# A change to a kernel

A Trainium2 kernel in raw Bass. Each change is traced through the code before it is run; then its result is given, and at the end why.

## The inputs

From the reference program:

~~~python
D_MODEL = 1024
BATCH = 1
SEQ = 256
DEPTH = 2
HEAD_DIM = 64
HEADS_PER_GROUP = 8
DILATION_GROUPS = ((128, 1), (512, 4), (2048, 16))
N_GROUPS = len(DILATION_GROUPS)
ATTN_WIDTH = N_GROUPS * HEADS_PER_GROUP * HEAD_DIM
ATTN_OUT_WIDTH = HEADS_PER_GROUP * HEAD_DIM
CONV_CH = D_MODEL
CONV_WIDTH = 31
D_FF = ((8 * D_MODEL // 3 + 255) // 256) * 256
IN_WIDTH = 3 * ATTN_WIDTH + 2 * CONV_CH + 2 * D_MODEL
ROPE_THETA = 10000.0
Q_BLOCK = 128
EPS = 1e-6
NEG = -1e30
MIX_WIDTH = D_MODEL
FOURIER_WIDTH = MIX_WIDTH // 2
N_HEADS = (MIX_WIDTH - FOURIER_WIDTH) // HEAD_DIM
N_KV_HEADS = 2
KV_GROUP = N_HEADS // N_KV_HEADS
WINDOW = 128
BLOCK = 128
D_FF_2 = 2816
CONV_WIDTH_2 = 3
Q_COLS = N_HEADS * HEAD_DIM
KV_COLS = N_KV_HEADS * HEAD_DIM
IN_COLS = FOURIER_WIDTH + Q_COLS + 2 * KV_COLS
_drawn_inputs = setup_inputs
def setup_inputs(seed=0):
    out = dict(first_inputs(seed))
    for name, value in second_inputs(seed + 1).items():
        if name != "x":
            out[name + "_2"] = value
    return out
def setup_inputs(seed=0):
    import zlib
    import numpy as np
    out = dict(_drawn_inputs(seed))
    spreads = {}
    factors = {'ffn1_norm': 3.976,
     'mix_norm': 4.738,
     'q_norm': 8.0,
     'k_norm': 8.0,
     'conv_ln_g': 3.813,
     'conv_ln_b': 3.227,
     'ffn2_norm': 4.735,
     'norm1_2': 3.7,
     'b_fourier_2': 3.787,
     'q_norm_2': 8.0,
     'k_norm_2': 8.0,
     'sink_2': 8.0,
     'g_fourier_out_2': 6.17,
     'g_attn_out_2': 5.374,
     'norm2_2': 5.554,
     'conv_b_2': 5.508}
    for name, (base, spread) in spreads.items():
        noise = np.random.default_rng([zlib.crc32(name.encode()), seed]).standard_normal(out[name].shape)
        drawn = base * np.exp(spread * noise) if base else spread * noise
        out[name] = __import__('jax').numpy.asarray(drawn.astype(out[name].dtype))
    for name, factor in factors.items():
        out[name] = (out[name] * factor).astype(out[name].dtype)
    return out
~~~

## The kernel

This version passes the check below. Parts that the changes do not touch are left out, as marked.

~~~python
import math
import numpy as np
import concourse.bass as bass
from concourse import mybir
F32 = mybir.dt.float32
F32R = mybir.dt.float32r
ALU = mybir.AluOpType
ACT = mybir.ActivationFunctionType
AX = mybir.AxisListType
P = 128
D = 1024
S = 256
KT = D // P
# ... lines 14 to 17 left out
HD = 64
HEADS = 8
GROUPS = 3
TAPS = 31
# ... lines 22 to 31 stand in the diff
V0 = QK0 + 12
GATE0 = V0 + 6
PROJ0 = GATE0 + 8
WOUT0 = PROJ0 + 12
# ... lines 36 to 47 left out
P1 = {}
P2 = {}
def _columns(table, spec):
    at = 0
# ... lines 52 to 55 left out
NP1 = _columns(P1, [("ffn1", 8), ("mix", 8), ("ffn2", 8), ("final", 8), ("glu_b", 16), ("qk_b", 24),
                    ("gate_b", 16), ("qk_g", 6), ("conv_w", 8 * TAPS), ("conv_b", 8), ("ln_g", 8),
                    ("ln_b", 8), ("proj_b", 8)])
NP2 = _columns(P2, [("norm1", 8), ("q_g", 1), ("k_g", 1), ("sink", 8), ("four_b", 4), ("four_g", 4),
# ... lines 60 to 66 stand in the diff
    return c in (B_K, B_V, B_SEQ) or B_WO0 <= c < B_FFN0
class Count:
    def __init__(self, start):
        self.n = dict(start)
        self.loops = []
        self.followed = set()
    def at(self, name, ahead=0):
        v = self.n.get(name, 0) + ahead
        for reg, per in self.loops:
            if per.get(name, 0):
                v = reg * per[name] + v
        return v
    def up(self, name, k=1):
        self.n[name] = self.n.get(name, 0) + k
        self.followed.add(name)
        return self.at(name)
    def enter(self, reg, per):
        self.loops.append((reg, per))
        before = dict(self.n), self.followed
        self.followed = set()
        return before
    def leave(self, before, times):
        _, per = self.loops.pop()
        before, outer = before
# ... lines 91 to 99 left out
PER_FFN2 = dict(_FFN_LOOP, tap0=2, conv3=2, link=2)
def _stream(chunks):
    return dict(hi=chunks, lo=chunks, pe=chunks, slot=chunks, load0=16 * chunks // 3,
                load1=16 * chunks // 3, load2=16 * chunks // 3)
def _ffns(n):
    return dict(half=n * (PAIRS - 1), up=n * JT, silu=n * JT, prod=n * JT, hidhi=n * JT, hid=n * JT, zero=n,
# ... lines 106 to 115 stand in the diff
    es=8, uhi=2, uh=2, ghi=4, g=4, fhi=2, f=2, yf=2, fsq=2, fstat=1, fstd=1, ysum=1, ystd=1, yn=1, mf=2,
    ya=2, yt=1, mixhi=4, mixh=4, tap0=JT, conv3=JT, link=1 + 2 + 1 + 1 + 2 * 3 + 16 + 16 + 1 + 1 + JT)
# ... lines 118 to 124 stand in the diff
def build(nc, d):
    sem = {n: nc.alloc_semaphore("s_" + n) for n in Semaphores.NAMES}
    load = [nc.alloc_semaphore(f"s_load{i}") for i in range(SLOTS)]
    state = {"at": -(-nc.sbuf_base // 64) * 64}
    def sb(name, shape, dt, at=None):
        size = int(np.prod(shape[1:])) * 4
        if at is None:
            at = state["at"]
            state["at"] += -(-size // 64) * 64
        return nc.alloc_sbuf_tensor_at(name, shape, dt, offset=at)
# ... lines 135 to 141 left out
    const = sb("const", [P, C["mask1"]], F32)
    eps = const[:, C["eps"]:C["eps"] + 1]
    ident_r = sb("ident_r", [P, P], F32R)
# ... lines 145 to 150 stand in the diff
    at_a = state["at"]
    qk = sb("qk", [P, 24, S], F32)
    s_hi = sb("s_hi", [P, KT, S], F32R, at_a)
    s_lo = sb("s_lo", [P, KT, S], F32R, at_a + KT * S * 4)
    at_v = state["at"]
    v_sb = sb("v", [P, 2, GROUPS * 512], F32)
# ... lines 157 to 162 left out
    at_u = state["at"]
    upad = sb("upad", [P, KT, UPW], F32)
    yt_hi = sb("yt_hi", [P, 4, S], F32R, at_u)
    yt_lo = sb("yt_lo", [P, 4, S], F32R, at_u + 4096)
    cv = sb("cv", [P, KT, S], F32)
# ... lines 168 to 173 stand in the diff
    qn = sb("qn", [P, 2, 2, S], F32)
# ... lines 175 to 180 stand in the diff
    f_hi = sb("f_hi", [P, 4, S], F32R, at_a)
    f_lo = sb("f_lo", [P, 4, S], F32R, at_a + 4096)
    qk2 = sb("qk2", [P, 5, S], F32, at_a + 8192)
# ... lines 184 to 186 left out
    g_hi = sb("g_hi", [P, 2, 2, 512], F32R, at_u)
    g_lo = sb("g_lo", [P, 2, 2, 512], F32R, at_u + 8192)
    yf = sb("yf", [P, 4, S], F32, at_u + 16384)
    mask2_in = sb("mask2_in", [P, 2 * S], F32, at_u + 16384)
    ysq = sb("ysq", [P, 4, S], F32, at_u + 20480)
    ya = sb("ya", [P, 4, S], F32, at_u + 24576)
    assert at_u + 28672 <= at_t
    bank = [nc.alloc_psum_tensor(f"bank{i}", [P, 512], F32) for i in range(8)]
    ident = const[:, C["ident"]:C["ident"] + P]
    ones = const[:, C["ones"]:C["ones"] + P]
    heads = const[:, C["heads"]:C["heads"] + P]
    rot = const[:, C["rot"]:C["rot"] + P]
    nmx, den, rden, mx, nsink, esink = (small[:, 16 * i:16 * i + 16] for i in range(6))
    def col(table, name, i=0):
        return prm[:, table[name] + i:table[name] + i + 1]
    def two(t):
        return t.rearrange("p (j s) -> p j s", j=2)
# ... lines 204 to 207 left out
    def sp_program(sp):
        cnt = Count({})
        sp.dma_start(x[:, :, :], d["x"]).then_inc(sem["xld"], 16)
        def chunk(c, src, half):
            sp.wait_ge(sem["lo"], cnt.up("lo"))
            w = CW // 2 if half else CW
            sp.dma_start(raw[:, c % SLOTS, 0:w], src[:, 0:w]).then_inc(load[c % SLOTS], 16)
        def ffn_stream(layer_reg, stream, cb, chunks):
            with sp.Fori(0, PAIRS) as i:
# ... lines 217 to 219 left out
                cnt.leave(before, PAIRS)
        with sp.Fori(0, L) as l:
            layer = cnt.enter(l, dict(lo=CHUNKS1))
# ... lines 223 to 228 stand in the diff
            cnt.leave(layer, L)
        with sp.Fori(0, L) as l:
            layer = cnt.enter(l, dict(lo=CHUNKS2))
            chunk(0, d["w2"][l * CHUNKS2], False)
            sp.dma_start(mask2_in[:, :], d["const"][:, C["mask2"]:NCONST]).then_inc(sem["bv"], 16)
# ... lines 234 to 239 left out
    def pe_program(pe):
        cnt = Count(dict(lo=SLOTS))
        mm = nc.tensor.matmul
        def mm3(out, w_hi, w_lo, a_hi, a_lo, start=False):
            mm(out, w_hi, a_hi, start=start, stop=False, skip_group_check=True)
            mm(out, w_hi, a_lo, start=False, stop=False, skip_group_check=True)
            return mm(out, w_lo, a_hi, start=False, stop=True, skip_group_check=True)
        def take(name, k=1):
            pe.wait_ge(sem[name], cnt.up(name, k))
# ... lines 249 to 259 left out
        def norm_stat(squares):
            pe.wait_ge(sem["const"], 16)
# ... lines 262 to 303 left out
        def qk_tail(i, n, width=2 * S):
            w = [2 * S] * (n - 1) + [width]
            if 1 <= i <= n:
                take("zsq")
                if i >= 2:
                    pe.wait_ge(sem["qstd"], cnt.at("qstd", i - 1))
                wi = w[i - 1]
                mm(bank[7][:, 0:wi], heads, zsq[:, 0:wi // S, :], start=True, stop=True).then_inc(sem["qstat"], 1)
            if i >= 2:
                take("qn")
                if i >= 3:
# ... lines 315 to 320 stand in the diff
                    pe.wait_ge(sem["p"], cnt.at("p", 2 * h - 1 + qt))
                width = sum(g[-1] for g in groups)
                mm(bank[2 + qt][:, 0:width], ident_r[:, :], mask_r[:, qt, 0:width], start=True, stop=False,
                   skip_group_check=True)
                at = 0
                for q, k, r, n in groups:
                    cols = slice(0, S) if n == S else slice(qt * P, (qt + 1) * P)
                    last = mm(bank[2 + qt][:, at:at + n], q[r:r + HD, qt * P:(qt + 1) * P], k[r:r + HD, cols],
                              start=False, stop=True, skip_group_check=True)
                    at += n
                last.then_inc(sem["s"], 1)
        def transposes(h, blocks):
            for qt in range(2):
                pe.wait_ge(sem["p"], cnt.at("p", 2 * h + qt + 1))
                if h >= 1:
                    pe.wait_ge(sem["ptc"], cnt.at("ptc", 2 * h - 1 + qt))
# ... lines 337 to 339 left out
                last.then_inc(sem["pt"], 1)
        def values(h, vs):
            if h >= 2:
                pe.wait_ge(sem["y"], cnt.at("y", h - 1))
            for qt in range(2):
                pe.wait_ge(sem["ptc"], cnt.at("ptc", 2 * h + qt + 1))
# ... lines 346 to 350 left out
        def heads_done():
            cnt.up("p", 16)
            cnt.up("nm", 16)
            take("ptc", 16)
            take("y", 8)
        def y_transposes():
# ... lines 357 to 361 left out
            last.then_inc(sem["yt"], 1)
        def groups1(h):
            r = HD * (h % 2)
            return [(qk[:, 4 * g + h // 2, :], qk[:, 12 + 4 * g + h // 2, :], r, S if g == 0 else P)
                    for g in range(GROUPS)]
        def values1(h):
            def vs(qt):
                def v(g, kt):
                    return v_sb[:, kt, g * 512 + h * HD:g * 512 + (h + 1) * HD]
                return [v(0, 0), v(0, 1), v(1, qt), v(2, qt)]
            return vs
        def layer1():
            ffn(0, PER_FFN1, True)
            norm_stat(sq)
            for t in range(8):
                c = GLU0 + t
# ... lines 378 to 412 stand in the diff
                    pe.wait_ge(sem["gate"], cnt.at("gate", t - 1))
                pairs(GATE0 + t, bank[t % 2], 0, KT, h_hi, h_lo, True)
                transposes(t, 4)
# ... lines 416 to 420 left out
            take("gate", 8)
            cnt.up("gate")
            for t in range(KT):
                take("conv")
                last = mm(bank[0][:, 0:S], ones, cv[:, t, :], start=(t == 0), stop=(t == KT - 1))
            last.then_inc(sem["mu"], 1)
            for p in range(4):
                take("csq")
                for j in range(2):
                    last = mm(bank[1][:, 0:S], ones, cv[:, 2 * p + j, :], start=(p + j == 0), stop=(p == 3 and j == 1))
# ... lines 431 to 544 left out
    def act_program(act):
        cnt = Count(dict(pe=SLOTS))
        fn = nc.scalar.activation
        def take(name, k=1):
            act.wait_ge(sem[name], cnt.up(name, k))
        def split(c, half=False):
            s = c % SLOTS
            w = CW // 2 if half else CW
            act.wait_ge(load[s], cnt.up(f"load{s}", 16))
            act.wait_ge(sem["pe"], cnt.up("slot"))
            fn(hi[:, s, 0:w], raw[:, s, 0:w], ACT.Copy).then_inc(sem["hi"], 1)
        def norm(h_too=True):
            for p in range(4):
                take("x")
                fn(sq[:, 2 * p:2 * p + 2, :], x[:, 2 * p:2 * p + 2, :], ACT.Square).then_inc(sem["sq"], 1)
            act.wait_ge(sem["const"], 16)
            take("stat")
            fn(std[:, 0, :], bank[7][:, 0:S], ACT.Sqrt, scale=1.0 / D, bias=eps).then_inc(sem["std"], 1)
            if h_too:
                for p in range(4):
                    take("h32")
                    fn(h_hi[:, 2 * p:2 * p + 2, :], sq[:, 2 * p:2 * p + 2, :], ACT.Copy).then_inc(sem["hhi"], 1)
        def scaled_input():
            for p in range(4):
                take("h32")
                fn(h_hi[:, 2 * p:2 * p + 2, :], sq[:, 2 * p:2 * p + 2, :], ACT.Copy).then_inc(sem["hhi"], 1)
                take("x")
                fn(xsq[:, 2 * p:2 * p + 2, :], x[:, 2 * p:2 * p + 2, :], ACT.Square).then_inc(sem["sq"], 1)
        def scaled_std():
            act.wait_ge(sem["const"], 16)
            take("stat")
            fn(std[:, 0, :], bank[7][:, 0:S], ACT.Sqrt, scale=1.0 / D, bias=eps).then_inc(sem["std"], 1)
        def silu(u, gate_of):
            fn(silu_t[:, u, :], gate_of[:, u, 0, :], ACT.Silu).then_inc(sem["silu"], 1)
# ... lines 579 to 581 left out
        def hidden(u):
            take("prod")
            fn(hid_hi[:, u, :], prod_t[:, u, :], ACT.Copy).then_inc(sem["hidhi"], 1)
# ... lines 585 to 611 left out
        def qk_step(i, n, chunk_bank, bias, width=2 * S):
            w = [2 * S] * (n - 1) + [width]
            if 1 <= i <= n:
                take("qstat")
                wi = w[i - 1]
                fn(std[:, 0:wi // S, :], two(bank[7][:, :])[:, 0:wi // S, :], ACT.Sqrt, scale=1.0 / HD,
                   bias=eps).then_inc(sem["qstd"], 1)
            if i < n:
                take("pe")
                if i >= 1:
                    take("qn")
                wi = w[i]
                for j in range(wi // S):
                    src = chunk_bank[:, j * S:(j + 1) * S]
                    if bias is None:
                        last = fn(z[:, j, :], src, ACT.Copy)
                    else:
                        last = fn(z[:, j, :], src, ACT.Identity, bias=bias(2 * i + j))
                last.then_inc(sem["z"], 1)
                take("z")
# ... lines 632 to 637 stand in the diff
                i = 2 * h + qt
                fn(p_sb[:, qt, 0:width], bank[2 + qt][:, 0:width], ACT.Exp, scale=HD ** -0.5,
                   bias=nmx[:, i:i + 1], accum_out=den[:, i:i + 1]).then_inc(sem["p"], 1)
        def pt_copies(h, blocks):
            for qt in range(2):
                take("pt")
                if h >= 1 and qt == 0:
                    take("o")
                fn(pt_sb[:, qt, 0:blocks, :], bank[4 + qt][:, 0:blocks * P].rearrange("p (b q) -> p b q", b=blocks),
                   ACT.Copy).then_inc(sem["ptc"], 1)
        def layer1():
            take("prm")
            ffn1(0)
            norm()
            for t in range(8):
                c = GLU0 + t
                split(c + 2)
                take("pe")
                if t >= 2:
                    act.wait_ge(sem["u"], cnt.at("u", t - 1))
# ... lines 658 to 671 stand in the diff
                split(GATE0 + t + 2, half_chunk_1(GATE0 + t + 2))
                exps(t, 2 * S)
                take("pe")
                for j in range(2):
                    last = fn(gate[:, 2 * t + j, :], bank[t % 2][:, j * S:(j + 1) * S], ACT.Identity,
                              bias=col(P1, "gate_b", 2 * t + j))
                last.then_inc(sem["gate"], 1)
                pt_copies(t, 4)
            take("o")
            take("conv", 8)
            take("yt")
            for b in range(2):
                fn(yt_hi[:, 2 * b:2 * b + 2, :], two(bank[4 + b][:, :]), ACT.Copy).then_inc(sem["ythi"], 1)
            take("gate", 8)
            fn(gate[:, :, :], gate[:, :, :], ACT.Sigmoid).then_inc(sem["gate"], 1)
            cnt.up("gate")
            for p in range(4):
                take("cc", 2)
                fn(cv[:, 2 * p:2 * p + 2, :], sq[:, 2 * p:2 * p + 2, :], ACT.Square).then_inc(sem["csq"], 1)
            take("cvar")
            fn(std[:, 0, :], bank[1][:, 0:S], ACT.Sqrt, scale=1.0 / D, bias=eps).then_inc(sem["cstd"], 1)
            for p in range(4):
                take("cn")
                for j in range(2):
                    t = 2 * p + j
                    last = fn(cv[:, t, :], sq[:, t, :], ACT.Silu, scale=col(P1, "ln_g", t), bias=col(P1, "ln_b", t))
                last.then_inc(sem["cs"], 1)
            for p in range(4):
                take("cs")
                fn(s_hi[:, 2 * p:2 * p + 2, :], cv[:, 2 * p:2 * p + 2, :], ACT.Copy).then_inc(sem["cshi"], 1)
            for p in range(4):
# ... lines 703 to 707 left out
                fn(h_hi[:, 2 * p:2 * p + 2, :], sq[:, 2 * p:2 * p + 2, :], ACT.Copy).then_inc(sem["mixhi"], 1)
# ... lines 709 to 734 left out
                def at(u):
                    return lambda q: prm[:, bass.ds(i * 16 + (P2["conv"] + 16 + 8 * u + q), 1)]
# ... lines 737 to 751 left out
        def high_part(out, full, name):
            return fn(out, full, ACT.Copy).then_inc(sem[name], 1)
        def layer2():
# ... lines 755 to 767 left out
            for t in range(8):
# ... lines 769 to 774 left out
                if t % 2 == 0:
                    take("pe")
                    for b in range(2):
                        src = bank[b][:, :]
# ... lines 779 to 782 left out
                        else:
                            for j in range(2):
                                m = 2 * b + j
                                last = fn(yf[:, m, :], src[:, j * S:(j + 1) * S], ACT.Identity,
                                          bias=col(P2, "four_b", m))
# ... lines 788 to 790 left out
            for b in range(2):
                take("yf")
                fn(ysq[:, 2 * b:2 * b + 2, :], yf[:, 2 * b:2 * b + 2, :], ACT.Square).then_inc(sem["fsq"], 1)
# ... lines 794 to 798 left out
            fn(small[:, 92:94], small[:, 90:92], ACT.Sqrt, scale=1.0 / 512, bias=eps).then_inc(sem["ystd"], 1)
            take("fstat")
            fn(std[:, 0, :], bank[7][:, 0:S], ACT.Sqrt, scale=1.0 / 512, bias=eps).then_inc(sem["fstd"], 1)
# ... lines 802 to 805 left out
            for b in range(2):
                for j in range(2):
                    last = fn(ya[:, 2 * b + j, :], bank[4 + b][:, j * S:(j + 1) * S], ACT.Identity,
                              scale=col(P2, "attn_g", 2 * b + j))
# ... lines 810 to 817 left out
        act.dma_start(prm_all[:, :], d["prm"]).then_inc(sem["prmld"], 16)
        act.dma_start(const[:, :], d["const"][:, 0:C["mask1"]]).then_inc(sem["const"], 16)
# ... lines 820 to 827 left out
            before = cnt.enter(l, PER_LAYER2)
            layer2()
            cnt.leave(before, L)
# ... lines 831 to 836 stand in the diff
            return start["pe"] + (c + 1)
        def link(ins):
            ins.then_inc(sem["link"], 1)
            v.wait_ge(sem["link"], cnt.up("link"))
        def split(c, half=False):
            s = c % SLOTS
            w = CW // 2 if half else CW
            take("hi")
            v.tensor_tensor(lo[:, s, 0:w], raw[:, s, 0:w], hi[:, s, 0:w].bitcast(F32), ALU.subtract)\
                .then_inc(sem["lo"], 1)
        def low_part(out, full, high, name):
            return v.tensor_tensor(out, full, high.bitcast(F32), ALU.subtract).then_inc(sem[name], 1)
        def norm(table, gain, final=False):
            take("std")
            link(v.reciprocal(rstd[:, 0, :], std[:, 0, :]))
            for p in range(4):
                for j in range(2):
                    t = 2 * p + j
                    last = v.scalar_tensor_tensor((x if final else sq)[:, t, :], x[:, t, :], col(table, gain, t),
                                                  rstd[:, 0, :], ALU.mult, ALU.mult)
# ... lines 857 to 874 left out
        def up(u, c, out):
            v.wait_ge(sem["pe"], c)
            v.tensor_tensor(out, two(bank[u][:, :]), rstd[:, :, :], ALU.mult).then_inc(sem["up"], 1)
        def product(u, value_of):
            take("silu")
            v.tensor_tensor(prod_t[:, u, :], silu_t[:, u, :], value_of[:, u, 1, :], ALU.mult).then_inc(sem["prod"], 1)
# ... lines 881 to 887 left out
        def add_to_x(b, p, factor):
            v.scalar_tensor_tensor(x[:, 2 * p:2 * p + 2, :], two(bank[b][:, :]), factor,
                                   x[:, 2 * p:2 * p + 2, :], ALU.mult, ALU.add).then_inc(sem["x"], 1)
# ... lines 891 to 930 left out
        def qk_step(i, n, dst, gains, cos, sin, width=2 * S):
            w = [2 * S] * (n - 1) + [width]
            if 1 <= i <= n:
                take("qstd")
                nt = w[i - 1] // S
                out = qn[:, (i + 1) % 2, 0:nt, :]
                link(v.reciprocal(out, std[:, 0:nt, :]))
                v.scalar_tensor_tensor(out, z[:, 0:nt, :], gains(i - 1), out, ALU.mult, ALU.mult)\
                    .then_inc(sem["qn"], 1)
            if i >= 2:
                nt = w[i - 2] // S
                take("rot")
                for j in range(nt):
                    v.tensor_tensor(t1[:, j, :], qn[:, i % 2, j, :], cos, ALU.mult)
                    last = v.tensor_tensor(t2[:, j, :], bank[6][:, j * S:(j + 1) * S], sin, ALU.mult)
# ... lines 946 to 951 stand in the diff
                i = 2 * h + qt
                link(v.reduce_max(mx[:, i:i + 1], bank[2 + qt][:, 0:width], AX.X))
                if sink is None:
                    ins = v.tensor_scalar(nmx[:, i:i + 1], mx[:, i:i + 1], -(HD ** -0.5), None, ALU.mult)
                else:
                    ins = v.tensor_scalar(nmx[:, i:i + 1], mx[:, i:i + 1], -(HD ** -0.5), sink, ALU.mult, ALU.min)
                ins.then_inc(sem["nm"], 1)
        def head_out(h, sink=False):
            take("o")
            i = 2 * h
            if sink:
                take("es")
                link(v.tensor_tensor(den[:, i:i + 2], den[:, i:i + 2], esink[:, i:i + 2], ALU.add))
            link(v.reciprocal(rden[:, i:i + 2], den[:, i:i + 2]))
            for qt in range(2):
# ... lines 967 to 974 stand in the diff
                        t = 2 * q + j
                        src = upad[:, t, k:k + S]
                        w = col(P1, "conv_w", t * TAPS + k)
                        if k == 0:
                            ins = v.tensor_scalar(cv[:, t, :], src, w, col(P1, "conv_b", t), ALU.mult, ALU.add)
                        else:
                            v.wait_ge(sem["link"], before[j])
                            ins = v.scalar_tensor_tensor(cv[:, t, :], src, w, cv[:, t, :], ALU.mult, ALU.add)
                        if k < TAPS - 1:
                            ins.then_inc(sem["link"], 1)
                            before[j] = cnt.up("link")
                        else:
                            ins.then_inc(sem["conv"], 1)
                        yield
        def layer1(l):
            start["pe"] = cnt.at("pe")
# ... lines 991 to 1005 stand in the diff
                take("sig")
# ... lines 1007 to 1043 stand in the diff
                take("ythi")
                low_part(yt_lo[:, 2 * b:2 * b + 2, :], two(bank[4 + b][:, :]), yt_hi[:, 2 * b:2 * b + 2, :], "yth")
            take("mu")
            for t in range(KT):
                v.scalar_tensor_tensor(evens_first(sq[:, t, :]), natural(bank[0][:, 0:S]), -1.0 / D,
                                       natural(cv[:, t, :]), ALU.mult, ALU.add).then_inc(sem["cc"], 1)
            take("cstd")
            link(v.reciprocal(rstd[:, 0, :], std[:, 0, :]))
            for p in range(4):
                for j in range(2):
                    last = v.tensor_tensor(sq[:, 2 * p + j, :], sq[:, 2 * p + j, :], rstd[:, 0, :], ALU.mult)
# ... lines 1055 to 1058 left out
            take("gate", 9)
            for p in range(4):
# ... lines 1061 to 1064 left out
                v.tensor_tensor(t1[:, :, :], two(a[:, :]), gate[:, 2 * p:2 * p + 2, :], ALU.mult)
                for j in range(2):
                    last = v.scalar_tensor_tensor(t2[:, j, :], b[:, j * S:(j + 1) * S], col(P1, "proj_b", 2 * p + j),
                                                  gate[:, 8 + 2 * p + j, :], ALU.add, ALU.mult)
                link(last)
                v.tensor_tensor(sq[:, 2 * p:2 * p + 2, :], t1[:, :, :], t2[:, :, :], ALU.add).then_inc(sem["mix"], 1)
                take("mixhi")
                low_part(h_lo[:, 2 * p:2 * p + 2, :], sq[:, 2 * p:2 * p + 2, :], h_hi[:, 2 * p:2 * p + 2, :], "mixh")
            for m in range(KT):
                split(WOUT0 + m + 2, half_chunk_1(WOUT0 + m + 2))
                if m % 2:
                    v.wait_ge(sem["pe"], pe_after(WOUT0 + m))
                    p = m // 2
                    v.scalar_tensor_tensor(x[:, 2 * p:2 * p + 2, :], two(bank[OUT_BANKS[p]][:, :]), 1.0,
                                           x[:, 2 * p:2 * p + 2, :], ALU.mult, ALU.add).then_inc(sem["x"], 1)
# ... lines 1080 to 1110 left out
                def at(u):
                    return lambda q: prm[:, bass.ds(i * 16 + (P2["conv"] + 16 + 8 * u + q), 1)]
# ... lines 1113 to 1127 left out
        def layer2(l):
            start["pe"] = cnt.at("pe")
            v.wait_ge(sem["x"], cnt.at("x", 4))
            v.tensor_copy(prm[:, 0:NP2], prm_all[:, bass.ds(l * NP2 + L * NP1, NP2)]).then_inc(sem["prm"], 1)
# ... lines 1132 to 1136 left out
            v.tensor_copy(mask_r[:, :, 0:S], two(mask2_in[:, :])).then_inc(sem["mask"], 1)
# ... lines 1138 to 1177 left out
            for b in range(4):
                take("mixhi")
                src = yf if b < 2 else ya
                low_part(h_lo[:, 2 * b:2 * b + 2, :], src[:, 2 * (b % 2):2 * (b % 2) + 2, :],
                         h_hi[:, 2 * b:2 * b + 2, :], "mixh")
            for m in range(KT):
                split(B_WO0 + m + 2, half_chunk_2(B_WO0 + m + 2))
                if m % 2:
                    v.wait_ge(sem["pe"], pe_after(B_WO0 + m))
                    p = m // 2
                    v.scalar_tensor_tensor(x[:, 2 * p:2 * p + 2, :], two(bank[OUT_BANKS[p]][:, :]), 1.0,
                                           x[:, 2 * p:2 * p + 2, :], ALU.mult, ALU.add).then_inc(sem["x"], 1)
# ... lines 1190 to 1210 left out
    with nc.Block() as block:
        @block.sync
        def _(sp):
            sp_program(sp)
            sp.wait_ge(sem["x"], 4 + L * (PER_LAYER1["x"] + PER_LAYER2["x"]))
            sp.dma_start(d["out"], x[:, :, :]).then_inc(sem["out"], 16)
            sp.wait_ge(sem["out"], 16)
        @block.tensor
        def _(pe):
            pe_program(pe)
        @block.scalar
        def _(act):
            act_program(act)
        @block.vector
        def _(v):
# ... lines 1226 to 1247 left out
def _constants():
    c = np.zeros((P, NCONST), np.float32)
    i = np.arange(P)
    c[:, C["ident"]:C["ident"] + P] = np.eye(P)
    c[:, C["ones"]:C["ones"] + P] = 1
    c[:, C["heads"]:C["heads"] + P] = (i[:, None] // HD == i[None, :] // HD)
    rot = np.zeros((P, P), np.float32)
    for m in range(P):
        low = m % HD < HD // 2
        rot[m + HD // 2 if low else m - HD // 2, m] = -1 if low else 1
    c[:, C["rot"]:C["rot"] + P] = rot
    inv = (np.float32(10000.0) ** (-np.arange(0, HD, 2, dtype=np.float32) / np.float32(HD))).astype(np.float32)
    ang = (np.arange(S, dtype=np.float32)[:, None] * inv[None, :]).astype(np.float32)
    cos, sin = np.cos(ang).T[i % (HD // 2)], np.sin(ang).T[i % (HD // 2)]
    order = _order1()
    c[:, C["cos1"]:C["cos1"] + S], c[:, C["sin1"]:C["sin1"] + S] = cos[:, order], sin[:, order]
    c[:, C["cos2"]:C["cos2"] + S], c[:, C["sin2"]:C["sin2"] + S] = cos, sin
    for qt in range(2):
        q = order[qt * P:(qt + 1) * P][:, None]
        own = order[qt * P:(qt + 1) * P][None, :]
        valid = [np.abs(q - order[None, :]) <= 64]
        for dil, w_sub in ((4, 64), (16, 64)):
            valid.append(((q - own) % dil == 0) & (np.abs(q - own) // dil <= w_sub))
        at = C["mask1"] + qt * 2 * S
        c[:, at:at + 2 * S] = np.where(np.concatenate(valid, axis=1), 0, NEG)
        q = (qt * P + i)[:, None]
# ... lines 1274 to 1280 stand in the diff
    return (np.cos(a) / math.sqrt(n)).astype(np.float32), (np.sin(a) / math.sqrt(n)).astype(np.float32)
def _layout(i):
    w1, bv, prm = [], [], []
    for l in range(L):
        ch = _ffn_chunks(i["ffn1_w_up"][l], i["ffn1_w_down"][l], True)
        w = i["w_in"][l]
        aw = GROUPS * 512
# ... lines 1288 to 1292 left out
        for g in range(GROUPS):
# ... lines 1294 to 1307 left out
        prm += [_feature_major(i[n][l]) for n in ("ffn1_norm", "mix_norm", "ffn2_norm", "final_norm")]
        prm += [_feature_major(b[3 * aw:3 * aw + 2 * D]), _feature_major(b[0:2 * aw]), _feature_major(b[3 * aw + 2 * D:]),
                gains, i["conv_w"][l].reshape(TAPS, KT, P).transpose(2, 1, 0).reshape(P, KT * TAPS)]
        prm += [_feature_major(i[n][l]) for n in ("conv_b", "conv_ln_g", "conv_ln_b", "b_conv_proj")]
# ... lines 1312 to 1314 left out
    for l in range(L):
        w = i["w_in_2"][l]
        u, q, k, v = w[:, 0:512], w[:, 512:1024], w[:, 1024:1152], w[:, 1152:1280]
        q = q.reshape(D, 2, 4, HD).transpose(0, 2, 1, 3).reshape(D, 512)
# ... lines 1319 to 1321 left out
        ch.append(_chunk([m[st * P:(st + 1) * P] for st in range(2) for m in (cos_s, -sin_s)]))
# ... lines 1323 to 1328 left out
        taps = np.concatenate([cw, cb[None]]).reshape(4, 2, JT, P).transpose(3, 2, 1, 0).reshape(P, JT * 8)
        prm += [_feature_major(i["norm1_2"][l]), np.tile(i["q_norm_2"][l], 2)[:, None],
                np.tile(i["k_norm_2"][l], 2)[:, None], np.broadcast_to(i["sink_2"][l], (P, HEADS)),
                _feature_major(i["b_fourier_2"][l]), _feature_major(i["g_fourier_out_2"][l]),
# ... lines 1333 to 1339 stand in the diff
    arrays = {k: np.ascontiguousarray(a) for k, a in _layout({k: np.asarray(a) for k, a in inputs.items()}).items()}
    nc = _bacc.Bacc("TRN2", target_bir_lowering=False, num_devices=1)
    d = {k: nc.dram_tensor("in_" + k, a.shape, F32, kind="ExternalInput").ap() for k, a in arrays.items()}
    d["out"] = nc.dram_tensor("out_x", (P, KT, S), F32, kind="ExternalOutput").ap()
# ... lines 1344 to 1346 left out
    return np.ascontiguousarray(got.transpose(2, 1, 0).reshape(1, S, D))
~~~

## The check

Each version is built for the chip and then run in the instruction-level simulator with its race detector on. The run must end, and the outputs must be finite and agree with the reference within bounds. A version can fail by a data race, a semaphore race, a deadlock, NaN or inf, wrong values, a read of memory that it has not written, or a refusal by the build. The simulator fills memory that was never written with NaN and refuses most reads of bytes that still belong to an earlier tile.

## Change 1, to the kernel above

~~~diff
--- before.py
+++ after.py
@@ -22,10 +22,13 @@
 HALF = TAPS // 2
 EPS = 1e-6
 NEG = -1e30
+TAPS_GLU, TAPS_QK, TAPS_V, TAPS_HEAD = 5, 5, 5, 14
 SLOTS = 3
 CW = 16 * P
 UPW = 2 * HALF + S
 OUT_BANKS = (6, 0, 1, 2)
+QK_CHUNKS = 6
+ROWS = 4 * QK_CHUNKS
 FFN_CHUNKS = JT + PAIRS
 GLU0 = FFN_CHUNKS
 QK0 = GLU0 + 8
@@ -60,7 +63,15 @@
                     ("attn_g", 4), ("norm2", 8), ("conv", JT * 8)])
 C = {}
 NCONST = _columns(C, [("ident", P), ("ones", P), ("heads", P), ("rot", P), ("cos1", S), ("sin1", S),
-                      ("cos2", S), ("sin2", S), ("eps", 1), ("mask1", 4 * S), ("mask2", 2 * S)])
+                      ("cos2", S), ("sin2", S), ("eps", 1),
+                      ("sums", 4 * QK_CHUNKS - 2), ("mask1", 4 * S), ("mask2", 2 * S)])
+V_BANKS = ((4, 2), (0, 1), (4, 2))
+def spread_at(i):
+    if 8 <= i < 8 + QK_CHUNKS:
+        return [i - 8]
+    if 14 <= i < 17:
+        return [QK_CHUNKS + 2 * (i - 14), QK_CHUNKS + 2 * (i - 14) + 1]
+    return []
 def half_chunk_1(c):
     return PROJ0 <= c < FFN2_0
 def half_chunk_2(c):
@@ -106,10 +117,10 @@
                 dpair=3 * n)
 PER_LAYER1 = dict(
     _stream(CHUNKS1), **_ffns(2), x=16, sq=16, stat=4, std=4, h32=12, hhi=12, h=12, prm=1,
-    bv=32, mask=1, sig=8, u=8, z=12, zsq=12, qstat=12, qstd=12, qn=12, rot=12, qk=12, v=3, gate=9,
+    bv=48, mask=1, sig=8, u=8, z=12, qstat=12, qstd=2, qrstd=2, qbc=12, rot=12, rope=12, qk=12, bg=1, v=3, gate=9,
     s=16, nm=16, p=16, pt=16, ptc=16, o=8, y=8, yt=1, ythi=2, yth=2,
     conv=8, mu=1, cc=8, csq=4, cvar=1, cstd=1, cn=4, cs=4, cshi=4, csh=4, mix=4, mixhi=4, mixh=4,
-    link=2 + 4 + KT * (TAPS - 1) + 2 * 12 + 16 + 8 + 1 + 4)
+    link=2 + 4 + KT * (TAPS - 1) + 12 + 16 + 8 + 1 + 4)
 PER_LAYER2 = dict(
     _stream(CHUNKS2), **_ffns(1), x=8, sq=8, stat=2, std=2, h32=8, hhi=8, h=8, prm=1,
     bv=16, mask=1, z=3, zsq=3, qstat=3, qstd=3, qn=3, rot=3, qk=3, v=1, s=16, nm=16, p=16, pt=16, ptc=16, o=8, y=8,
@@ -118,7 +129,7 @@
 class Semaphores:
     NAMES = ("const", "prmld", "xld", "bv", "hi", "lo", "pe", "x", "sq", "stat", "std", "h32", "hhi", "h",
              "prm", "zero", "silu", "prod", "hidhi", "hid", "half", "sig", "u", "z", "zsq", "qstat",
-             "qstd", "qn", "rot", "qk", "v", "gate", "s", "nm", "p", "pt", "ptc", "o", "y", "yt",
+             "qstd", "qrstd", "qbc", "bg", "qn", "rot", "rope", "qk", "v", "gate", "s", "nm", "p", "pt", "ptc", "o", "y", "yt",
              "ythi", "yth", "conv", "mu", "cc", "csq", "cvar", "cstd", "cn", "cs", "cshi", "csh",
              "mix", "mixhi", "mixh", "link", "out", "nat", "up", "tap0", "dpair", "mask", "conv3", "es", "uhi", "uh", "ghi", "g",
              "fhi", "f", "yf", "fsq", "fstat", "fstd", "ysum", "ystd", "yn", "mf", "ya")
@@ -145,6 +156,7 @@
     mask_r = sb("mask_r", [P, 2, 2 * S], F32R)
     prm_all = sb("prm_all", [P, L * (NP1 + NP2)], F32)
     prm = sb("prm", [P, max(NP1, NP2)], F32)
+    qk_bg = sb("qk_bg", [P, 2 * ROWS // 2], F32)
     std = sb("std", [P, 2, S], F32)
     rstd = sb("rstd", [P, 2, S], F32)
     small = sb("small", [P, 96], F32)
@@ -168,6 +180,7 @@
     gate = sb("gate", [P, 16, S], F32)
     bv = sb("bv", [P, GROUPS * 512], F32, at_u + (KT * UPW + KT * S) * 4)
     mask_in = sb("mask_in", [P, 4 * S], F32, at_u + (KT * UPW + KT * S) * 4 + 6144)
+    spread = sb("spread", [ROWS, ROWS * HD], F32, at_u + (KT * UPW + KT * S) * 4 + 10240)
     at_t = state["at"]
     z = sb("z", [P, 2, S], F32)
     zsq = sb("zsq", [P, 2, S], F32)
@@ -175,6 +188,8 @@
     y_sb = sb("y_sb", [P, 2, 512], F32, state["at"])
     t1 = sb("t1", [P, 2, S], F32)
     t2 = sb("t2", [P, 2, S], F32)
+    zg = sb("zg", [P, 3, 2, S], F32, at_t)
+    zgsq = sb("zgsq", [P, 2, S], F32, at_t + 6144)
     p_sb = sb("p_sb", [P, 2, 2 * S], F32, at_t)
     pt_sb = sb("pt_sb", [P, 2, 4, P], F32, at_t + 4096)
     sgm = sb("sgm", [P, 2, S], F32, at_t)
@@ -223,6 +238,7 @@
             ffn_stream(l, d["w1"], 0, CHUNKS1)
             sp.dma_start(bv[:, :], d["bv"][l]).then_inc(sem["bv"], 16)
             sp.dma_start(mask_in[:, :], d["const"][:, C["mask1"]:C["mask2"]]).then_inc(sem["bv"], 16)
+            sp.dma_start(spread[:, :], d["spread"]).then_inc(sem["bv"], 16)
             for c in range(GLU0, FFN2_0):
                 chunk(c, d["w1"][l * CHUNKS1 + c], half_chunk_1(c))
             ffn_stream(l, d["w1"], FFN2_0, CHUNKS1)
@@ -315,6 +331,30 @@
                     pe.wait_ge(sem["qk"], cnt.at("qk", i - 2))
                 wi = w[i - 2]
                 mm(bank[6][:, 0:wi], rot, qn[:, i % 2, 0:wi // S, :], start=True, stop=True).then_inc(sem["rot"], 1)
+        def qk_tail1(i):
+            if 1 <= i <= 2 * QK_CHUNKS:
+                take("z")
+                m = (i - 1) % QK_CHUNKS
+                if i - 1 == QK_CHUNKS:
+                    pe.wait_ge(sem["qstd"], cnt.at("qstd", 1))
+                for j in range(2):
+                    w = C["sums"] + ROWS - 2 - 2 * (2 * m + j)
+                    last = mm(bank[7][0:ROWS, 0:S], const[:, w:w + ROWS], zgsq[:, j, :], start=(m + j == 0),
+                              stop=(m == QK_CHUNKS - 1 and j == 1), skip_group_check=True)
+                last.then_inc(sem["qstat"], 1)
+                if i >= 2:
+                    take("rope")
+                mm(bank[6][:, :], rot, zg[:, (i - 1) % 3, :, :], start=True, stop=True).then_inc(sem["rot"], 1)
+            for c in spread_at(i):
+                if c % QK_CHUNKS == 0:
+                    take("qrstd")
+                if c >= 2:
+                    take("qk")
+                for j in range(2):
+                    t = 2 * (c % QK_CHUNKS) + j
+                    last = mm(bank[3 + 2 * (c % 2)][:, j * S:(j + 1) * S], spread[:, t * P:(t + 1) * P],
+                              rstd[0:ROWS, c // QK_CHUNKS, :], start=True, stop=True)
+                last.then_inc(sem["qbc"], 1)
         def score(h, groups):
             for qt in range(2):
                 if h >= 1:
@@ -378,35 +418,34 @@
                 if t >= 3:
                     pe.wait_ge(sem["u"], cnt.at("u", t - 2))
                 pairs(c, bank[c % 3], 0, KT, h_hi, h_lo, True, ready="h" if t == 0 else None)
+            pe.wait_ge(sem["bv"], cnt.up("bv", 48))
             for i in range(12):
                 c = QK0 + i
                 if i < 3:
                     pe.wait_ge(sem["u"], cnt.at("u", 6 + i))
                 else:
-                    pe.wait_ge(sem["z"], cnt.at("z", i - 2))
+                    pe.wait_ge(sem["z"], cnt.at("z", i - 2 - max(i - 1, 0)))
                 pairs(c, bank[c % 3], 0, KT, h_hi, h_lo, True)
-                qk_tail(i, 12)
+                qk_tail1(i)
             cnt.up("u", 8)
-            v_banks = [(3, 4), (5, 2), (0, 1)]
             for j in range(6):
                 c, g = V0 + j, j // 2
-                if j == 2:
-                    take("z", 12)
                 take("lo")
                 for k in range(4):
                     kt = 4 * (j % 2) + k
                     for st in range(2):
-                        out = bank[v_banks[g][st]][:, :]
+                        if j == 4 and k == 0 and st == 0:
+                            take("v")
+                        out = bank[V_BANKS[g][st]][:, :]
                         a_hi, a_lo = (t[:, kt, st * P:(st + 1) * P] for t in (h_hi, h_lo))
                         w_hi, w_lo = (t[:, c % SLOTS, k * 512:(k + 1) * 512] for t in (hi, lo))
                         last = mm3(out, a_hi, a_lo, w_hi, w_lo, start=(kt == 0))
                 last.then_inc(sem["pe"], 1)
-                if j < 2:
-                    qk_tail(12 + j, 12)
-            take("qk", 12)
+                qk_tail1(12 + j)
+            take("rope")
+            take("qk", 2)
             take("mask")
-            cnt.up("qstd", 12)
-            take("v", 3)
+            take("v", 2)
             score(0, groups1(0))
             for t in range(8):
                 if t >= 2:
@@ -632,6 +671,26 @@
                 fn(zsq[:, 0:wi // S, :], z[:, 0:wi // S, :], ACT.Square).then_inc(sem["zsq"], 1)
             if i == n:
                 take("qn")
+        def qk_step1(i):
+            if i in (QK_CHUNKS + 1, 2 * QK_CHUNKS + 1):
+                act.wait_ge(sem["qstat"], cnt.at("qstat", 1))
+                cnt.up("qstat")
+                fn(std[0:ROWS, 0, :], bank[7][0:ROWS, 0:S], ACT.Sqrt, scale=1.0 / HD, bias=eps[0:ROWS])\
+                    .then_inc(sem["qstd"], 1)
+            take("pe")
+            if i < 2 * QK_CHUNKS:
+                src = bank[(QK0 + i) % 3]
+                if i >= 3:
+                    take("rope")
+                for j in range(2):
+                    t = 2 * i + j
+                    fn(zg[:, i % 3, j, :], src[:, j * S:(j + 1) * S], ACT.Identity, scale=col(P1, "qk_g", i // 2),
+                       bias=qk_bg[:, t:t + 1])
+                if i % QK_CHUNKS:
+                    take("qstat")
+                for j in range(2):
+                    last = fn(zgsq[:, j, :], src[:, j * S:(j + 1) * S], ACT.Square, bias=col(P1, "qk_b", 2 * i + j))
+                last.then_inc(sem["z"], 1)
         def exps(h, width):
             for qt in range(2):
                 take("nm")
@@ -658,14 +717,11 @@
                 fn(sgm[:, t % 2, :], bank[c % 3][:, S:2 * S], ACT.Sigmoid, bias=col(P1, "glu_b", 8 + t))\
                     .then_inc(sem["sig"], 1)
             take("u", 8)
-            for i in range(12):
+            take("bg")
+            for i in range(2 * QK_CHUNKS + 6):
                 split(QK0 + i + 2)
-                qk_step(i, 12, bank[(QK0 + i) % 3], lambda t: col(P1, "qk_b", t))
-            for j in range(6):
-                split(V0 + j + 2)
-                if j == 0:
-                    qk_step(12, 12, None, None)
-                take("pe")
+                qk_step1(i)
+            take("rope", 3)
             take("v", 3)
             take("qk", 12)
             for t in range(8):
@@ -831,6 +887,7 @@
     def dve_program(v):
         cnt = Count(dict(pe=SLOTS))
         start = {}
+        roped = {}
         def take(name, k=1):
             v.wait_ge(sem[name], cnt.up(name, k))
         def pe_after(c):
@@ -946,6 +1003,16 @@
                 link(last)
                 t = 2 * (i - 2)
                 v.tensor_tensor(dst[:, t:t + nt, :], t1[:, 0:nt, :], t2[:, 0:nt, :], ALU.add).then_inc(sem["qk"], 1)
+        def rope1(i, cos, sin):
+            take("rot")
+            v.tensor_tensor(t1[:, :, :], zg[:, i % 3, :, :], cos, ALU.mult)
+            link(v.tensor_tensor(t2[:, :, :], two(bank[6][:, :]), sin, ALU.mult))
+            v.tensor_tensor(qk[:, 2 * i:2 * i + 2, :], t1[:, :, :], t2[:, :, :], ALU.add).then_inc(sem["rope"], 1)
+        def qk_scale(c):
+            take("qbc")
+            v.wait_ge(sem["rope"], roped["rope"] + c + 1)
+            t = qk[:, 2 * c:2 * c + 2, :]
+            v.tensor_tensor(t, two(bank[3 + 2 * (c % 2)][:, :]), t, ALU.mult).then_inc(sem["qk"], 1)
         def row_max(h, width, sink=None):
             for qt in range(2):
                 take("s")
@@ -967,8 +1034,9 @@
                 last = v.tensor_scalar(y_sb[:, qt, h * HD:(h + 1) * HD], bank[6 + h % 2][:, qt * HD:(qt + 1) * HD],
                                        rden[:, i + qt:i + qt + 1], None, ALU.mult)
             last.then_inc(sem["y"], 1)
-        def conv_taps():
+        def conv_taps(u_done):
             for q in range(4):
+                v.wait_ge(sem["u"], u_done + (2 * q + 2))
                 before = [None, None]
                 for k in range(TAPS):
                     for j in range(2):
@@ -991,15 +1059,26 @@
             v.wait_ge(sem["x"], cnt.at("x", 4))
             v.tensor_copy(prm[:, 0:NP1], prm_all[:, bass.ds(l * NP1, NP1)]).then_inc(sem["prm"], 1)
             take("prm")
+            for g in range(2 * GROUPS):
+                last = v.tensor_scalar(qk_bg[:, 4 * g:4 * g + 4], prm[:, P1["qk_b"] + 4 * g:P1["qk_b"] + 4 * g + 4],
+                                       col(P1, "qk_g", g), None, ALU.mult)
+            last.then_inc(sem["bg"], 1)
+            roped["rope"] = cnt.at("rope")
             ffn1(0, "ffn1")
             norm(P1, "mix")
             cnt.up("x", 4)
             v.wait_ge(sem["const"], 16)
-            take("bv", 32)
+            take("bv", 48)
             v.tensor_copy(ident_r[:, :], ident)
             v.tensor_copy(mask_r[:, :, :].rearrange("p a b -> p (a b)"), mask_in[:, :]).then_inc(sem["mask"], 1)
             v.memset(upad[:, :, 0:HALF], 0.0)
             v.memset(upad[:, :, HALF + S:UPW], 0.0)
+            u_done = cnt.at("u")
+            cnt.up("u", 8)
+            conv = conv_taps(u_done)
+            def some_taps(n):
+                for _ in range(n):
+                    next(conv, None)
             for t in range(8):
                 c = GLU0 + t
                 split(c + 2)
@@ -1007,37 +1086,40 @@
                 v.scalar_tensor_tensor(natural(upad[:, t, HALF:HALF + S]), evens_first(bank[c % 3][:, 0:S]),
                                        col(P1, "glu_b", t), evens_first(sgm[:, t % 2, :]), ALU.add, ALU.mult)\
                     .then_inc(sem["u"], 1)
-            take("u", 8)
-            conv = conv_taps()
-            def some_taps(n):
-                for _ in range(n):
-                    next(conv, None)
+                if t >= 2:
+                    some_taps(TAPS_GLU)
             c1, s1 = const[:, C["cos1"]:C["cos1"] + S], const[:, C["sin1"]:C["sin1"] + S]
+            c1, s1 = (t.unsqueeze(1).broadcast_to([P, 2, S]) for t in (c1, s1))
             def qk_at(i):
-                qk_step(i, 12, qk, lambda i: col(P1, "qk_g", i // 2), c1, s1)
+                if 2 <= i < 2 * QK_CHUNKS + 2:
+                    rope1(i - 2, c1, s1)
+                if i in (QK_CHUNKS + 1, 2 * QK_CHUNKS + 1):
+                    take("qstd")
+                    v.reciprocal(rstd[0:ROWS, i // (2 * QK_CHUNKS), :], std[0:ROWS, 0, :]).then_inc(sem["qrstd"], 1)
+                for c in spread_at(i - 1):
+                    qk_scale(c)
             for i in range(12):
                 split(QK0 + i + 2)
                 qk_at(i)
-                some_taps(7)
+                some_taps(TAPS_QK)
             for j in range(6):
                 split(V0 + j + 2)
-                if j < 2:
-                    qk_at(12 + j)
+                qk_at(12 + j)
                 if j % 2:
                     v.wait_ge(sem["pe"], pe_after(V0 + j))
                     g = j // 2
                     for st in range(2):
-                        b = [(3, 4), (5, 2), (0, 1)][g][st]
+                        b = V_BANKS[g][st]
                         last = v.tensor_tensor(v_sb[:, st, g * 512:(g + 1) * 512], bank[b][:, :],
                                                bv[:, g * 512:(g + 1) * 512], ALU.add)
                     last.then_inc(sem["v"], 1)
-                some_taps(11)
+                some_taps(TAPS_V)
             for t in range(8):
                 row_max(t, 2 * S)
                 split(GATE0 + t + 2, half_chunk_1(GATE0 + t + 2))
                 if t:
                     head_out(t - 1)
-                some_taps(14)
+                some_taps(TAPS_HEAD)
             head_out(7)
             some_taps(8 * TAPS)
             for b in range(2):
@@ -1274,7 +1356,10 @@
         at = C["mask2"] + qt * S
         c[:, at:at + S] = np.where(np.abs(q - np.arange(S)[None, :]) <= 128, 0, NEG)
     c[:, C["eps"]] = EPS
+    c[:, C["sums"] + ROWS - 2:C["sums"] + ROWS] = (i[:, None] // HD == np.arange(2)[None, :])
     return c
+def _spread():
+    return np.repeat(np.eye(ROWS, dtype=np.float32), HD, axis=1)
 def _dft(n):
     k = np.outer(np.arange(n), np.arange(n)) % n
     a = 2 * np.pi * k / n
@@ -1333,7 +1418,7 @@
                 _feature_major(i["g_attn_out_2"][l]), _feature_major(i["norm2_2"][l]), taps]
     x = i["x"][0][_order1()].T.reshape(KT, P, S).transpose(1, 0, 2)
     return dict(x=x, w1=np.stack(w1), w2=np.stack(w2), bv=np.stack(bv), prm=np.concatenate(prm, axis=1),
-                const=_constants())
+                const=_constants(), spread=_spread())
 def kernel(**inputs):
     import concourse.bacc as _bacc
     from concourse.bass_utils import run_bass_kernel_spmd as _run
~~~

### Trace

1. The hunks in order.
   - Constants: TAPS_* values, `QK_CHUNKS = 6`, `ROWS = 24`.
   - Columns: `("sums", 4 * QK_CHUNKS - 2)` goes in between `eps` and `mask1`; `V_BANKS` and `spread_at` are added.
   - Counts: `bv=48`, `qstd=2`, and `qrstd`, `qbc`, `rope` and `bg` are new; `zsq` and `qn` leave layer 1; the link total drops by 12.
   - Names: four semaphores are added.
   - SBUF: `qk_bg`, `spread`, `zg` and `zgsq`.
   - SP: a third DMA on `bv`.
   - PE: `qk_tail1` on banks 7, 6, 3 and 5; new waits and new V banks.
   - ACT: `qk_step1`, `take("bg")`, one loop of 18.
   - DVE: `rope1`, `qk_scale`, `conv_taps(u_done)`, and the `qk_bg` products.
   - Host: the `sums` columns are filled, `_spread()` is added, and there is a new input.

2. Layout of the new overlays. `zg` takes 3*2*256*4 = 6144 bytes at `at_t` and `zgsq` 2048 more, ending at `at_t + 8192`. `z`, `zsq` and `qn` together cover 2048 + 2048 + 4096 = 8192, so `t1` begins right there and is untouched. `sgm` shares the first bytes of `zg`; ACT runs `take("u", 8)` before its first `zg` write. `spread` needs 1536*4 = 6144 bytes at offset 10240, ending at 16384, exactly the size of `gate`. The first `gate` write follows ACT's `take("qk", 12)`, which follows every `qbc`.

3. Does `spread` arrive in time? PE waits `bv` at 48, the full count of three DMAs of 16, so no partial completion passes. DVE also waits for 48.

4. PE's `z` wait for bank reuse. At i = 3, PE has already taken z at i = 1 and 2. The offset is 3 - 2 - 2 = -1, giving base + 1: chunk 0 evacuated, whose bank (c % 3) is reused. At i = 11, ten are taken and the offset is -1, giving base + 9, chunk 8. Right.

5. Bank 7 statistics. Chunk 0's matmul has `start=True`, and chunk 5 stops. The second group begins at i = 7 after the `qstd` wait, so ACT has read the first sums. ACT reads after `qstat` reaches 6 at i = 7. The increment is on the last matmul itself. In program order PE's i = 6 tail has produced that sixth `qstat`, before the wait at its own i = 7, so no cycle appears.

6. Rotation ring. PE's matmul for chunk m into bank 6 takes `rope` for chunk m - 1, and `rope1` raises it after reading `zg` and bank 6. ACT's rewrite of slot i % 3 takes `rope` from i = 3, meaning chunk i - 3 is done. Chunk i - 3's matmul over `zg` is also complete, since `rot` preceded `rope`. `zgsq` is reused after `take("qstat")`; at i = 6 that take is skipped, leaving a question. At i = 6 ACT has taken five `qstat`, so chunk 5's sum may still be reading `zgsq` when chunk 6's squares are written.

7. Correction to step 6: at i = 6, `if i % QK_CHUNKS` is false. ACT waited at i = 1..5 for qstat 1..5, sums of chunks 0..4. Chunk 5's sum is the sixth, issued by PE in its i = 6 tail after the i = 6 pairs. ACT at i = 6 does `take("pe")` for those pairs, but the tail follows them. The added wait at `i in (7, 13)` comes one trip too late, unless something else orders it: `take("rope")` at i = 6 means chunk 3. PE's `z` wait in the tail is for chunk 5, already raised. So ACT's write of `zgsq` for chunk 6 is not ordered with PE's read for chunk 5. Checking the count once more: `cnt.at("qstat", 1)` is evaluated at i = 7 and i = 13 only. The order is missing on the printed lines, a possible race.

8. The window of the selector matmul: `w = C["sums"] + ROWS - 2 - 2 * (2 * m + j)`, read as `const[:, w:w + ROWS]`. For m = 0, j = 0, w = sums + 22 and the end is sums + 46. For m = 2, j = 1, w = sums + 12, ending at sums + 36. For m = 5, j = 1, w = sums, ending at sums + 24. The span needed is 46 columns, 2*ROWS - 2.

9. What is allocated? `sums` has 4*6 - 2 = 22 columns, so `mask1` = sums + 22. `const` is `sb("const", [P, C["mask1"]], F32)` and its DMA loads columns up to `C["mask1"]`. The first window starts exactly at the tensor's end and covers 24 columns beyond; even the last window overruns by 2. Every one of the twelve windows leaves the tensor.

10. Could the bytes beyond be meaningful? mask1 = 4*128 + 4*256 + 1 + 22 = 1559 columns, 6236 bytes. The slot is rounded to 6272, so 9 columns of padding are never written, and `ident_r` follows. The ones that `_constants` puts at sums + 22 and sums + 23 land in `mask1`'s first two columns in DRAM, outside the loaded part, and also alter the mask after it is filled. The Trainium skill says an access past a tensor's row runs into whatever lies next in the same partition (SBUF page); nothing wraps. Unchecked, the first matmul would therefore read unwritten padding.

11. Remaining places. `qk_scale` waits `qbc` and `rope`; banks 3 and 5 are disjoint from `V_BANKS`. Bank 4 and 2 reuse at j = 4 waits `v`. `conv_taps` waits `u` for two tiles at each quarter, and the first taps run at t = 2 with those issued. The link reduction by 12 matches `rope1`'s single link and the dropped reciprocal link. `qk_bg` is written before `bg`, and ACT waits.

12. Weighing: the out-of-bounds slices are certain, met at the first selector matmul or as it is built. The `zgsq` ordering gap comes later; the corrupted mask columns would give wrong values later still. The forecast is an out-of-bounds access on `const`; a shape refusal by the builder is the nearest alternative, if slices are clamped.

Verdict before the run: it reads memory that it has not written, or goes out of bounds (chance of passing: 3 in 100).

### Result

The version was refused by the build.

~~~text
IndexError: slice (Some(1559), Some(1583), None) for dimension 1 is out of range [0, 1559] for [128, 1559]
  line 1302, in _: pe_program(pe)
  line 578, in pe_program: layer1()
  line 429, in layer1: qk_tail1(i)
  line 342, in qk_tail1: last = mm(bank[7][0:ROWS, 0:S], const[:, w:w + ROWS], zgsq[:, j, :], start=(m + j == 0),
~~~

## Trying a fix

Steps 8 and 9 found this fault: the slice 1559 to 1583 is the first 24-column window, starting where the [128, 1559] `const` ends. `sums` needs `2 * ROWS - 2` = 46 columns. Step 7's `zgsq` gap at i = 6 also needs an uncounted sixth `qstat` wait.

~~~diff
--- before.py
+++ after.py
@@ -65,5 +65,5 @@
 NCONST = _columns(C, [("ident", P), ("ones", P), ("heads", P), ("rot", P), ("cos1", S), ("sin1", S),
                       ("cos2", S), ("sin2", S), ("eps", 1),
-                      ("sums", 4 * QK_CHUNKS - 2), ("mask1", 4 * S), ("mask2", 2 * S)])
+                      ("sums", 2 * ROWS - 2), ("mask1", 4 * S), ("mask2", 2 * S)])
 V_BANKS = ((4, 2), (0, 1), (4, 2))
 def spread_at(i):
@@ -687,6 +687,8 @@
                     fn(zg[:, i % 3, j, :], src[:, j * S:(j + 1) * S], ACT.Identity, scale=col(P1, "qk_g", i // 2),
                        bias=qk_bg[:, t:t + 1])
+                if i:
+                    act.wait_ge(sem["qstat"], cnt.at("qstat", 1))
                 if i % QK_CHUNKS:
-                    take("qstat")
+                    cnt.up("qstat")
                 for j in range(2):
                     last = fn(zgsq[:, j, :], src[:, j * S:(j + 1) * S], ACT.Square, bias=col(P1, "qk_b", 2 * i + j))
~~~

With 46 columns every window lies inside `const`, and the pair of ones lands in rows 2t and 2t + 1, clear of `mask1`. The tensor grows by 96 bytes per partition. At i = 6 ACT now waits for chunk 5's sum, which needs only `z` already raised, so no cycle appears; the count stays 12. Left-out lines, the SBUF total and a fault hidden by the early refusal remain the risks. Chance of passing: 82 in 100.

The patched version passed the check.

The run confirms that 46 columns hold every window; the patched version was not run on a chip. The patch cures the refusal. Its second hunk supplies the order that step 7 found missing and gives up the overlap of chunk 6's squares with chunk 5's sum. No run tested that hunk alone, so the pass does not prove that a checker would have objected without it. The check found no other fault.

## Why change 1 failed

The rule that decides the case is that a slice whose bounds are plain Python numbers must lie inside the declared shape of its tensor when it is taken; it comes from the message. Before the change the printed slices of `const` were whole named blocks, the last being `eps`, so none could pass the end. The wider `sums` also puts the two columns of ones back inside the part that is loaded, clear of the mask.

On a chip. The build refuses this version, so no program exists and nothing reaches a chip.

The trace in hindsight. Steps 8 and 9 reached the cause with the right numbers. Step 12 left the moment open: the slices would be "met at the first selector matmul or as it is built", and a shape refusal by the builder was "the nearest alternative, if slices are clamped". The builder did not clamp. It compared the bounds with the declared width and refused with an `IndexError`, so the read of unwritten memory that the verdict named first never came about. `const` has a declared width and `w` is a plain Python number, so the slice can be judged while `pe_program` is traced, before any simulation. The skill text cited in step 10 concerns access patterns that run past a row on the chip, not a slice that the builder checks.

The gap of step 7 holds on the printed lines, though no run showed it: at i = 6 `if i % QK_CHUNKS` skips the `qstat` wait before `zgsq` is rewritten. The patched version waits there for the sixth increment without counting it, and counts it at i = 7 as before.

To carry over. When a sliding window is cut from a packed constant block, compute its first and last bounds against the declared width of the tensor. If the bounds are plain Python numbers and one overruns, expect the build to refuse the slice before any memory is read.
